# A change to a kernel

A Trainium2 kernel in Tile. Each change is traced through the code before it is run; then its result is given, and at the end why.

## The inputs

From the reference program:

~~~python
D_MODEL = 2048
BATCH = 1
SEQ = 256
DEPTH = 2
CHUNK = 64
Q_BLOCK = 128
D_MIX = D_MODEL
D_ATT = D_MIX // 2
D_SSM = D_MIX - D_ATT
N_HEADS = 8
HEAD_DV = D_ATT // N_HEADS
HEAD_DK = HEAD_DV // 2
SSM_GROUP = 16
N_GROUPS = D_SSM // SSM_GROUP
STATE = 64
N_BUCKETS = 32
MAX_DISTANCE = 128
EPS = 1e-6
NEG_INF = -1e30
D_IN = 4 * D_ATT + 2 * D_SSM
kernel_name = "hybrid_diffattn_s5_parallel_heads"
_drawn_inputs = setup_inputs
def setup_inputs(seed: int = 0) -> dict:
    key = jax.random.key(seed)
    ks = jax.random.split(key, 20)
    f32 = jnp.float32
    nrm = lambda k, shape, s: jax.random.normal(k, shape, f32) * s
    x = jax.random.normal(ks[0], (BATCH, SEQ, D_MODEL), f32)
    rel_bias = nrm(ks[1], (N_BUCKETS, N_HEADS), 0.1)
    pre_norm_g = 1.0 + nrm(ks[2], (DEPTH, D_MODEL), 0.02)
    post_norm_g = 1.0 + nrm(ks[3], (DEPTH, D_MODEL), 0.02)
    w_in = nrm(ks[4], (DEPTH, D_MODEL, D_IN), D_MODEL ** -0.5)
    lambda_q1 = nrm(ks[5], (DEPTH, HEAD_DK), 0.1)
    lambda_k1 = nrm(ks[6], (DEPTH, HEAD_DK), 0.1)
    lambda_q2 = nrm(ks[7], (DEPTH, HEAD_DK), 0.1)
    lambda_k2 = nrm(ks[8], (DEPTH, HEAD_DK), 0.1)
    subln_g = 1.0 + nrm(ks[9], (DEPTH, HEAD_DV), 0.02)
    ssm_a_re = -0.5 + nrm(ks[10], (DEPTH, N_GROUPS, STATE), 0.01)
    ssm_a_im = (math.pi * jnp.arange(STATE, dtype=f32))[None, None, :] + nrm(ks[11], (DEPTH, N_GROUPS, STATE), 0.01)
    ssm_log_dt = jax.random.uniform(ks[12], (DEPTH, N_GROUPS), f32, math.log(1e-3), math.log(1e-1))
    ssm_b_re = nrm(ks[13], (DEPTH, N_GROUPS, STATE, SSM_GROUP), (2 * SSM_GROUP) ** -0.5)
    ssm_b_im = nrm(ks[14], (DEPTH, N_GROUPS, STATE, SSM_GROUP), (2 * SSM_GROUP) ** -0.5)
    ssm_c_re = nrm(ks[15], (DEPTH, N_GROUPS, SSM_GROUP, STATE), (2 * STATE) ** -0.5)
    ssm_c_im = nrm(ks[16], (DEPTH, N_GROUPS, SSM_GROUP, STATE), (2 * STATE) ** -0.5)
    ssm_d = nrm(ks[17], (DEPTH, D_SSM), 1.0)
    w_glu = nrm(ks[18], (DEPTH, D_SSM, 2 * D_SSM), D_SSM ** -0.5)
    w_out = nrm(ks[19], (DEPTH, D_MIX, D_MODEL), D_MIX ** -0.5)
    return {"x": x, "rel_bias": rel_bias, "pre_norm_g": pre_norm_g, "post_norm_g": post_norm_g,
            "w_in": w_in, "lambda_q1": lambda_q1, "lambda_k1": lambda_k1,
            "lambda_q2": lambda_q2, "lambda_k2": lambda_k2, "subln_g": subln_g,
            "ssm_a_re": ssm_a_re, "ssm_a_im": ssm_a_im, "ssm_log_dt": ssm_log_dt,
            "ssm_b_re": ssm_b_re, "ssm_b_im": ssm_b_im, "ssm_c_re": ssm_c_re,
            "ssm_c_im": ssm_c_im, "ssm_d": ssm_d, "w_glu": w_glu, "w_out": w_out}
def setup_inputs(seed=0):
    import zlib
    import numpy as np
    out = dict(_drawn_inputs(seed))
    spreads = {}
    factors = {'subln_g': 2.802,
     'ssm_a_re': 8.0,
     'ssm_b_re': 3.039,
     'ssm_b_im': 3.097,
     'ssm_c_re': 3.063,
     'ssm_c_im': 3.01}
    for name, (base, spread) in spreads.items():
        noise = np.random.default_rng([zlib.crc32(name.encode()), seed]).standard_normal(out[name].shape)
        drawn = base * np.exp(spread * noise) if base else spread * noise
        out[name] = __import__('jax').numpy.asarray(drawn.astype(out[name].dtype))
    for name, factor in factors.items():
        out[name] = (out[name] * factor).astype(out[name].dtype)
    return out
~~~

## The kernel

This version passes the check below. Parts that the changes do not touch are left out, as marked.

~~~python
import math
from collections import deque
from contextlib import ExitStack
import concourse.bass as bass
import concourse.tile as tile
from concourse import mybir
from concourse._compat import with_exitstack
from concourse.masks import make_identity
F32 = mybir.dt.float32
F32R = mybir.dt.float32r
I32 = mybir.dt.int32
AF = mybir.ActivationFunctionType
ALU = mybir.AluOpType
AX = mybir.AxisListType
DEPTH = 2
D = 2048
HEADS = 8
NPAIR = 32
EPS = 1e-6
NK = 3.0 / 16.0
DK = math.sqrt(D)
NEG = -1e30
MAGIC = 12582912.0
SC = 70
Y0 = (80, 77)
W1 = 1
W2 = 3
TB = 38
PG = 1
CAP = 1500.0
RES = 0.0
SA = 51
SD = 2
SB = (75, 65)
SE = (2, 2)
PB = (80, 79)
PD = (1, 1)
F0 = 7
EB = 400
W3 = 4
WB = 1
LT = 6
LB = 2
SX = 144
NA = 2
TPS = ([(0, 1024), (1024, 1024)], [(0, 512), (512, 768), (1280, 768)])
WY = 2
UB = 1500
YS = (3, 3)
GELU_C = math.sqrt(2.0 / math.pi)
BUCKET_STARTS = [0, 1, 2, 3, 4, 5, 6, 7, 8, 12, 16, 23, 32, 46, 64, 91]
COL = {"q": 0, "k": 1024, "v": 2048, "za": 3072, "u": 4096, "zs": 5120}
@with_exitstack
def hybrid_trunk(ctx: ExitStack, tc, x, rel_bias, pre_norm_g, post_norm_g, w_in, lambda_q1, lambda_k1,
# ... lines 55 to 57 left out
    V, A, P, G, SY = nc.vector, nc.scalar, nc.tensor, nc.gpsimd, nc.sync
    cp = ctx.enter_context(tc.tile_pool(name="cp", bufs=1))
    rp = ctx.enter_context(tc.tile_pool(name="rp", bufs=1))
    wp = ctx.enter_context(tc.tile_pool(name="wp", bufs=5))
    sp = ctx.enter_context(tc.tile_pool(name="sp", bufs=3))
    tp = ctx.enter_context(tc.tile_pool(name="tp", bufs=3))
    t5 = ctx.enter_context(tc.tile_pool(name="t5", bufs=2))
    ty = ctx.enter_context(tc.tile_pool(name="ty", bufs=1))
    scp = ctx.enter_context(tc.tile_pool(name="sc", bufs=1))
    st = ctx.enter_context(tc.tile_pool(name="st", bufs=2))
    pa = ctx.enter_context(tc.tile_pool(name="pa", bufs=4, space=bass.MemoryType.PSUM))
    pb = ctx.enter_context(tc.tile_pool(name="pb", bufs=4, space=bass.MemoryType.PSUM))
    dp = ctx.enter_context(tc.tile_pool(name="dp", bufs=1, space=bass.MemoryType.DRAM))
    def R(i, name, dt=F32):
        return rp.tile([128, 2048], dt, tag=f"r{i}", name=name)
    def side(name):
        return pb.tile([128, 512], F32, tag="side", name=name)
    def acc(name):
        return pa.tile([128, 512], F32, tag="acc", name=name)
    def tmp(name):
        return tp.tile([128, 256], F32, tag="tmp", name=name)
    def tmp5(name):
        return t5.tile([128, 512], F32, tag="tmp5", name=name)
    load = [0.0]
    pload = [0.0]
    def tpose(o, i, idn):
        P.transpose(o, i, idn)
        pload[0] += 0.85 * i.shape[0]
    def cost(o):
        n = 1
        for d in o.shape[1:]:
            n *= d
        load[0] += 68 + n / 0.96
        return 68 + n / 0.96
    def mm4(o, l, r, start, stop):
        n, m = r.shape[-1], l.shape[-1]
        pload[0] += max(4 * n, 512) / 2.4 / (128 // max(m, 32)) * (1.0 if m > 64 else 1.7)
        mm(o, l, r, start, stop)
    def mm(o, l, r, start, stop):
        P.matmul(o, lhsT=l, rhs=r, start=start, stop=stop, skip_group_check=True)
    def tt(o, a, b, op):
        V.tensor_tensor(o, a, b, op=op)
        return cost(o)
    def mul(o, a, b):
        return tt(o, a, b, ALU.mult)
    def stt(o, a, s, b, op0, op1):
        V.scalar_tensor_tensor(out=o, in0=a, scalar=s, in1=b, op0=op0, op1=op1)
        return cost(o)
    def ts(o, a, s1, s2, op0, op1=None):
        if op1 is None:
            V.tensor_scalar(o, a, s1, None, op0=op0)
        else:
            V.tensor_scalar(o, a, s1, s2, op0=op0, op1=op1)
        return cost(o)
    def act(o, i, f, **kw):
        A.activation(out=o, in_=i, func=f, **kw)
    ident = cp.tile([128, 128], F32, name="ident")
    ones = cp.tile([128, 128], F32, name="ones")
    eye16 = cp.tile([128, 16], F32, name="eye16")
    bias = cp.tile([128, HEADS, 256], F32, name="bias")
    prm = cp.tile([128, 50], F32, name="prm")
    apow = cp.tile([128, 2, 64, 4], F32, name="apow")
    a4s = cp.tile([128, 2, 64], F32, name="a4s")
    cf = cp.tile([128, 2, 64], F32, name="cf")
    nlam = cp.tile([128, 2], F32, name="nlam")
    rbc = cp.tile([128, 256], F32, name="rbc")
    rst = cp.tile([128, 2, 2], F32, name="rst")
    ssx = cp.tile([128, 2, 5], F32, name="ssx")
    sso = cp.tile([128, 2, 5], F32, name="sso")
    t0t = cp.tile([128, 8, 64], F32, name="t0t")
    kt = cp.tile([128, 4, 2, 64], F32, name="kt")
    tabs = dp.tile([128, 3072], F32, name="tabs")
    tab = dp.tile([8, 384], F32, name="tab")
    uds = dp.tile([128, 2048], F32, name="uds")
    xsave = dp.tile([256, D], F32, name="xsave")
# ... lines 133 to 148 left out
    NCH = len(chunks)
    LAYER = NCH // DEPTH
    raw = {}
    split = {}
    def emit_dma(hs):
        if hs >= 2 * NCH:
            return
        l, seg, b = chunks[hs // 2]
        h = hs % 2
        t = wp.tile([128, 1024], F32, tag="raw", name="raw")
        raw[hs] = t
        if seg in ("u", "q", "k"):
            c0 = COL[seg] + 128 * b
            src = w_in_v[l][:, 8 * h:8 * h + 8, c0:c0 + 128]
        elif seg == "glu":
            k0, c0 = 4 * (b % 2) + 2 * h, 1024 * (1 - b // 2 % 2) + 512 * (b // 4)
            src = w_glu_v[l][:, k0:k0 + 2, c0:c0 + 512]
        elif seg == "U4":
            src = w_in_v[l][:, 4 * b + 2 * h:4 * b + 2 * h + 2, COL["u"]:COL["u"] + 512]
        elif seg == "out":
            k0, c0 = 4 * (b % 4) + 2 * h, 512 * (b // 4)
            src = w_out_v[l][:, k0:k0 + 2, c0:c0 + 512]
        else:
            k0, c0 = 4 * (b % 4) + 2 * h, COL[seg] + 512 * (b // 4)
            src = w_in_v[l][:, k0:k0 + 2, c0:c0 + 512]
        tv = t.rearrange("p (k c) -> p k c", k=src.shape[1])
        if hs == 0:
            for kk in range(2):
                SY.dma_start(out=tv[:, kk], in_=src[:, kk])
        else:
            SY.dma_start(out=tv, in_=src)
    weave = deque()
    late = {}
    urgent = deque()
    def fill(budget, force=False):
        while (budget > 0 and weave) or (urgent and (force or budget > 0)):
            if urgent:
                try:
                    budget -= next(urgent[0])
                except StopIteration:
                    urgent.popleft()
            if not weave or budget <= 0:
                continue
            try:
                budget -= next(weave[0])
            except StopIteration:
                weave.popleft()
    def emit_hi(hs, halves=False):
        if hs >= 2 * NCH:
            return
        if hs >= 2 * NCH - LT:
            hold = R((2, 3, 4, 5, 6, 8)[hs - 2 * NCH + LT], "hold", F32R)
            hi = hold[:, 0:1024]
            late[hs] = hold[:, 1024:2048]
        elif hs == 2 * LAYER - LB:
            hold = rp.tile([128, 2048], F32R, tag="U", name="hold")
            hi = hold[:, 0:1024]
            late[hs] = hold[:, 1024:2048]
        else:
            hi = sp.tile([128, 1024], F32R, tag="hi", name="hi")
        for p in range(1 + halves):
            c = slice(512 * p, 512 * p + 512) if halves else slice(0, 1024)
            act(hi[:, c], raw[hs][:, c], AF.Copy)
        split[hs] = (hi, None)
    def emit_lo(hs, budget, halves=False):
        if hs >= 2 * NCH:
            return
        src, hi = raw.pop(hs), split[hs][0]
        lo = late[hs] if hs in late else sp.tile([128, 1024], F32R, tag="lo", name="lo")
        hf = hi.bitcast(F32)
        if (weave and budget > 0) or urgent:
            budget = UB if urgent else budget
            fill(budget / 3)
            for p in range(2):
                c = slice(512 * p, 512 * p + 512)
                tt(lo[:, c], src[:, c], hf[:, c], ALU.subtract)
                fill(budget / 3)
        elif halves:
            for p in range(2):
                c = slice(512 * p, 512 * p + 512)
                tt(lo[:, c], src[:, c], hf[:, c], ALU.subtract)
        else:
            tt(lo, src, hf, ALU.subtract)
        split[hs] = (hi, lo)
    def newton_ops(o, v, n, i=0):
        y = st.tile([128, n], F32, tag=f"nwy{n}{i}", name="nwy")
        h = st.tile([128, n], F32, tag=f"nwh{n}{i}", name="nwh")
        yield ts(y.bitcast(I32), v.bitcast(I32), -0.5, float(0x5F380000), ALU.mult, ALU.add)
        yield mul(h, y, y)
        yield mul(h, h, v)
        yield stt(h, h, -10.0 / 3.0, h, ALU.add, ALU.mult)
        yield ts(v, v, 9.0 / 64.0, None, ALU.mult)
        yield stt(y, h, 5.0, y, ALU.add, ALU.mult)
        yield mul(h, y, y)
        yield mul(h, h, v)
        yield stt(o, h, -3.0, y, ALU.add, ALU.mult)
    def newton(o, v, n):
        for _ in newton_ops(o, v, n):
            pass
    S = {}
    gens = []
    starts = {}
    def at(hs, g):
        starts.setdefault(hs, []).append(g)
    waiting = {}
    def advance(g):
        waiting.pop(g, None)
        try:
            r = next(g)
            if r:
                waiting[g] = r
        except StopIteration:
            gens.remove(g)
    def run_first(hs):
        gens.extend(starts.pop(hs, []))
        for g in list(gens):
            if g not in waiting:
                advance(g)
    def run_second():
        room = 4
        again = True
        while again:
            again = False
            for g in list(gens):
                if waiting.get(g, 9) <= room:
                    room -= waiting[g]
                    advance(g)
                    again = True
    def until(key):
        while key not in S:
            yield
    def load_params():
        pt = R(7, "pt")
        SY.dma_start(out=pt[0:32, 0:128], in_=pre_norm_g.rearrange("l (k p) -> (l k) p", p=128))
        bt = R(8, "bt0")
        G.dma_start(out=pt[0:64, 128:256], in_=ssm_a_re.rearrange("l (m g) p -> (l m) (g p)", g=2))
        G.dma_start(out=pt[64:128, 128:256], in_=ssm_a_im.rearrange("l (m g) p -> (l m) (g p)", g=2))
        G.dma_start(out=pt[0:64, 256:258], in_=ssm_log_dt.rearrange("l (m g) -> (l m) g", g=2))
        G.dma_start(out=bt[0:32, 0:384], in_=onehot)
        G.dma_start(out=bt[0:32, 384:392], in_=rel_bias)
        G.dma_start(out=bt[0:16, 1408:1536], in_=ssm_d.rearrange("l (k p) -> (l k) p", p=128))
        G.dma_start(out=bt[16:18, 1408:1536], in_=subln_g)
        for i, v in enumerate((lambda_q1, lambda_k1, lambda_q2, lambda_k2)):
            G.dma_start(out=bt[0:2, 512 + 64 * i:576 + 64 * i], in_=v)
        S["pt"], S["bt0"] = pt, bt
    def params_gen():
        pt, bt = S["pt"], S["bt0"]
        V.tensor_copy(pt[0:64, 384:512].rearrange("p (g q) -> p g q", g=2),
                      pt[0:64, 256:258].unsqueeze(2).to_broadcast([64, 2, 64]))
        V.tensor_reduce(out=eye16, in_=ident.rearrange("p (a c) -> p c a", a=8), axis=AX.X, op=ALU.add)
        yield
        yield 2
        ps = side("psp")
        tpose(ps[:, 0:128], pt[:, 128:256], ident)
        tpose(ps[:, 128:192], pt[0:64, 384:512], ident[0:64, 0:64])
        mm4(ps[0:8, 192:512], bt[0:32, 384:392], bt[0:32, 0:320], True, True)
        ps2 = side("psp2")
        mm4(ps2[0:8, 0:64], bt[0:32, 384:392], bt[0:32, 320:384], True, True)
        tpose(ps2[:, 64:82], bt[0:18, 1408:1536], ident[0:18, 0:18])
        w = pt[:, 512:].rearrange("p (a c) -> p a c", c=64)
        names = {}
        def T(nm):
            names.setdefault(nm, len(names))
            return w[:, names[nm]]
        act(T("ar"), ps[:, 0:64], AF.Copy)
        act(T("ai"), ps[:, 64:128], AF.Copy)
        act(T("ld"), ps[:, 128:192], AF.Copy)
        act(bt[0:8, 1024:1344], ps[0:8, 192:512], AF.Copy)
        act(bt[0:8, 1344:1408], ps2[0:8, 0:64], AF.Copy)
        act(prm[:, 32:50], ps2[:, 64:82], AF.Copy)
        weave.append(params_ops(T, bt))
        SY.dma_start(out=tab, in_=bt[0:8, 1024:1408])
        yield from until("lam")
        yield 1
        psl = side("psl")
        mm4(psl[:, 0:2], ones[0:2], bt[0:2, 1796:1798], True, True)
        for l in range(2):
            ts(nlam[:, l:l + 1], psl[:, l:l + 1], -(0.8 - 0.6 * math.exp(-0.3 * l)), None, ALU.add)
        S["params"] = True
        while cur[0] < TB:
            yield
        SY.dma_start(out=tabs, in_=tab.rearrange("h r -> (h r)").unsqueeze(0).to_broadcast([128, 3072]))
        for _ in range(8):
            yield
        SY.dma_start(out=bias, in_=bass.AP(tensor=tabs.tensor, offset=tabs.offset + 127,
                                          ap=[[3071, 128], [384, 8], [1, 256]]))
        G.memset(bias[0:64, :, 192:256], NEG)
    def both(*gs):
        gs = list(gs)
        while gs:
            for g in list(gs):
                try:
                    yield next(g)
                except StopIteration:
                    gs.remove(g)
# ... lines 344 to 385 left out
        pr = [apow[:, 0, :, e] for e in range(4)]
# ... lines 387 to 389 left out
        def cf_ops():
            yield ts(T("nr"), pr[0], 1.0, None, ALU.subtract)
            yield mul(T("den"), T("ar"), T("ar"))
            yield mul(T("d2"), T("ai"), T("ai"))
            yield tt(T("den"), T("den"), T("d2"), ALU.add)
            V.reciprocal(out=T("den"), in_=T("den"))
            yield cost(T("den"))
            for o, p, q, op in ((0, T("nr"), pi[0], ALU.add), (1, pi[0], T("nr"), ALU.subtract)):
                yield mul(T("d2"), p, T("ar"))
                yield mul(T("d3"), q, T("ai"))
                yield tt(T("d2"), T("d2"), T("d3"), op)
                yield mul(cf[:, o], T("d2"), T("den"))
        def pow_ops():
            for e, s, o in ((1, 0, 0), (2, 1, 0), (3, 1, 1)):
                yield mul(T("p2"), pr[s], pr[o])
                yield mul(T("p3"), pi[s], pi[o])
                yield tt(pr[e], T("p2"), T("p3"), ALU.subtract)
                yield mul(T("p2"), pr[s], pi[o])
                yield mul(T("p3"), pi[s], pr[o])
                yield tt(pi[e], T("p2"), T("p3"), ALU.add)
# ... lines 410 to 414 left out
        lv = bt[0:2, 512:768].rearrange("p (a b d) -> p a b d", a=2, b=2)
        yield mul(lm, lv[:, :, 0], lv[:, :, 1])
        le = bt[0:2, 1792:1794]
        V.tensor_reduce(out=le, in_=lm, axis=AX.X, op=ALU.add)
# ... lines 419 to 423 left out
    def prep_gen(l, slots):
        K = f"{l}"
# ... lines 426 to 431 left out
        for a, src in enumerate((ssm_b_re, ssm_b_im)):
            SY.dma_start(out=bv[:, a], in_=src[l].rearrange("(m g) p c -> (g p) m c", g=2))
        cd = cn.rearrange("p (a b d q) -> p a b d q", a=2, b=8, d=2)
        for a, src in enumerate((ssm_c_re, ssm_c_im)):
            for d in range(2):
                SY.dma_start(out=cd[:, a, :, d], in_=src[l].rearrange("(b g) c p -> (g c) b p", g=8))
        for _ in range(4 if l else 6):
# ... lines 439 to 458 left out
        if l == 0:
            zb = rp.tile([128, 4096], F32, tag="big", name="zb")
# ... lines 461 to 542 left out
    def g_ops(l, ccv, tcn, gslots):
        while f"cmfree{l}" not in S:
            yield 100
        apl = [apow[:, a, 32 * l:32 * l + 32, :] for a in range(2)]
        gs = []
        for hf in range(2):
            gc = R(gslots[hf], "gc")
            gv = gc.rearrange("p (m a e c) -> p m a e c", m=16, a=2, e=4)
            ms = slice(16 * hf, 16 * hf + 16)
            cc = [ccv[:, a, ms].unsqueeze(2).to_broadcast([128, 16, 4, 16]) for a in range(2)]
            ap = [apl[a][:, ms].unsqueeze(3).to_broadcast([128, 16, 4, 16]) for a in range(2)]
# ... lines 554 to 563 left out
    def build(l, m):
        xt = S["xt"]
        pss = [side("psx")]
        pss.append(side("psx") if m == 0 else pss[0])
        for t in range(2):
            for i in range(2):
                k = 2 * m + i
                tpose(pss[i][:, 256 * i + 128 * t:256 * i + 128 * t + 128], xt[t][:, 128 * k:128 * k + 128], ident)
        for i in range(2):
            k = 2 * m + i
            act(S["hthi"][:, k], pss[i][:, 256 * i:256 * i + 256], AF.Copy, scale=pre_g[l][:, k:k + 1])
        for i in range(2):
            k = 2 * m + i
            stt(S["htlo"][:, k], pss[i][:, 256 * i:256 * i + 256], pre_g[l][:, k:k + 1],
                S["hthi"].bitcast(F32)[:, k], ALU.mult, ALU.subtract)
    def rstd_gen(l):
        xt = S["xt"]
        for n in range(4):
            for t in range(2):
                j = tmp5("junk")
                act(j, xt[t][:, 512 * n:512 * n + 512], AF.Square, accum_out=ssx[:, t, n:n + 1])
            yield
        dg = tmp("dg")
        def ops():
            v = st.tile([128, 2], F32, tag="nv", name="nv")
            V.tensor_reduce(out=v, in_=ssx, axis=AX.X, op=ALU.add)
            yield 70
            yield from newton_ops(rst[:, 0], v, 2)
            yield ts(rst[:, 1], rst[:, 0], -0.5 * NK * DK, None, ALU.mult)
            yield ts(rst[:, 0], rst[:, 0], -NK * DK, None, ALU.mult)
            for t in range(2):
                yield ts(dg[:, 128 * t:128 * t + 128], ident, rst[:, 0, t:t + 1], None, ALU.mult)
            S[f"rst{l}"] = True
        urgent.append(ops())
# ... lines 598 to 600 left out
        mm4(ps[:, 0:256], ones, dg, True, True)
        act(rbc, ps[:, 0:256], AF.Copy)
        S[f"rbc{l}"] = True
        yield
    def u_store(b0):
        cut = lambda t: t.rearrange("p (m b c) -> p m (b c)", m=4, b=8)[:, :, 64 * b0:64 * b0 + 256]
        SY.dma_start(out=cut(uds), in_=cut(S["u"]))
    def u_load(b0):
        src = uds.rearrange("(q g n) (m r) -> g m n q r", q=4, g=2, m=4)
        dst = S["U"].rearrange("p (q b) c -> p q (b c)", q=4)
        c = slice(64 * b0, 64 * b0 + 256)
        for g in range(2):
            for m in range(4):
                r = 64 * g + 16 * m
                SY.dma_start(out=dst[r:r + 16, :, c], in_=src[g, m, :, :, c])
    def toep_gen(l):
        S["t0"] = R(0, "t0").rearrange("p (j k i q c) -> p j k i q c", j=4, k=2, i=4, q=4)
# ... lines 618 to 635 left out
    def s_gen(l):
        yield from until(f"wi{l}")
        H = rp.tile([128, 2, NPAIR, 64], F32, tag="big", name="H")
        S["H"] = H
        G.memset(H[:, :, :, 0:1], 0.0)
        U = S["U"]
# ... lines 642 to 660 left out
    def scan_ops(l):
        H = S["H"]
        ar = apow[:, 0, 32 * l:32 * l + 32, 3].unsqueeze(1).to_broadcast([128, 2, 32])
        ai = a4s[:, :, 32 * l:32 * l + 32]
        for s in range(2, 64):
            t1 = scp.tile([128, 2, 32], F32, tag="sc1", name="sc1")
            t2 = scp.tile([128, 2, 32], F32, tag="sc2", name="sc2")
            yield mul(t1, H[:, :, :, s - 1], ar) + SC
            yield mul(t2, H[:, ::-1, :, s - 1], ai)
            yield tt(t1, t1, H[:, :, :, s], ALU.add) + SC
            yield tt(H[:, :, :, s], t1, t2, ALU.add) + SC
        S[f"h{l}"] = True
    def y_gen(l, j):
        H, U = S["H"], S["U"]
# ... lines 675 to 679 left out
        py = [side("psy"), side("psz")]
# ... lines 681 to 694 left out
        yt = ty.tile([128, 1024], F32, tag="y", name="y")
# ... lines 696 to 703 left out
        act(sq, sq, AF.Tanh, scale=GELU_C)
# ... lines 705 to 711 left out
        pg = side("psg")
# ... lines 713 to 715 left out
        hv = S["ghi"].rearrange("p (b c i) -> p i b c", b=8, i=4)[:, :, 2 * j:2 * j + 2]
        lv = S["glo"].rearrange("p (b c i) -> p i b c", b=8, i=4)[:, :, 2 * j:2 * j + 2]
# ... lines 718 to 721 left out
    BLK = (slice(256, 384), slice(0, 256))
    def soft_gen(l, h):
        q, k = S["q"], S["k"]
        if h == 0:
            S["att"] = R(2, "att")
            S["as"] = st.tile([128, 3, 16], F32, tag="as", name="as")
# ... lines 728 to 738 left out
        mx = st.tile([128, 4], F32, tag="mx", name="mx")
        sm = st.tile([128, 4], F32, tag="sm", name="sm")
# ... lines 741 to 751 left out
        V.reciprocal(out=rc, in_=sm.rearrange("p (m b) -> p m b", m=2))
        load[0] += 72
        cc = st.tile([128, 2], F32, tag="cc", name="cc")
# ... lines 755 to 758 left out
    def pv_gen(l, h):
# ... lines 760 to 767 left out
        wt = scp.tile([128, 384], F32, tag="wt", name="wt")
# ... lines 769 to 782 left out
        if h % 4 == 3:
            w = slice(2 * (h - 3), 2 * (h - 3) + 8)
            sc = st.tile([128, 8], F32, tag=f"scal{h // 4}", name="scal")
            lam_init = 0.8 - 0.6 * math.exp(-0.3 * l)
            def ops():
                a = st.tile([128, 8], F32, tag="a8", name="a8")
                yield mul(a, s1[:, 2, w], s1[:, 0, w])
                yield stt(a, a, 1.0 / 128, s1[:, 0, w], ALU.mult, ALU.mult)
                yield ts(a, a, EPS, None, ALU.add)
                yield from newton_ops(sc, a, 8)
                yield stt(sc, sc, -NK * (1.0 - lam_init), s1[:, 0, w], ALU.mult, ALU.mult)
                yield mul(sc.rearrange("p (h t) -> p h t", t=2), sc.rearrange("p (h t) -> p h t", t=2),
                          rst[:, 1].unsqueeze(1).to_broadcast([128, 4, 2]))
                S[f"scal{l}{h // 4}"] = sc
# ... lines 797 to 814 left out
    def evac(l, seg, b, ac):
# ... lines 816 to 822 left out
        elif seg in ("q", "k"):
            stt(S[seg][:, 256 * b:256 * b + 256], ac[0][:, 0:256], 0.125 if seg == "q" else 1.0, rbc, ALU.mult, ALU.mult)
        elif seg == "v":
            for t in range(2):
                c0 = 1024 * t + 512 * (b // 4)
                act(S["v"][:, c0:c0 + 512], ac[t], AF.Copy, scale=rst[:, 0, t:t + 1])
        elif seg in ("za", "zs"):
            th = []
            for t in range(2):
                th.append(tmp5("th"))
                act(th[t], ac[t], AF.Tanh, scale=rst[:, 1, t:t + 1])
            yield
            for t in range(2):
                c0 = 1024 * t + 512 * (b // 4)
                stt(S[seg][:, c0:c0 + 512], th[t], 1.0, ac[t], ALU.add, ALU.mult)
        elif seg == "glu":
            n = b // 4
            if b % 4 == 1:
                S["th"] = [tmp5("thg") for _ in range(2)]
                for t in range(2):
                    act(S["th"][t], ac[t], AF.Tanh, scale=0.25)
                yield
                for t in range(2):
                    c0 = 1024 * t + 512 * n
                    stt(S["th"][t], S["th"][t], 1.0, S["zs"][:, c0:c0 + 512], ALU.add, ALU.mult)
            else:
                g = S["th"]
                for t in range(2):
                    stt(g[t], ac[t], rst[:, 1, t:t + 1], g[t], ALU.mult, ALU.mult)
                yield
                for p in range(2):
# ... lines 854 to 860 left out
                    psv = ps.rearrange("p (i c) -> p i c", i=2)
                    act(S["mxhi"][:, k:k + 2], psv, AF.Copy, scale=0.25)
                    stt(S["mxlo"][:, k:k + 2], psv, 0.25, S["mxhi"].bitcast(F32)[:, k:k + 2], ALU.mult, ALU.subtract)
        elif seg == "out":
            n = b // 4
            for t in range(2):
                j = tmp5("junk")
                act(j, ac[t], AF.Square, accum_out=sso[:, t, n:n + 1])
            if n == 3:
                for t in range(2):
                    act(S["mg"][:, t, 1536:2048], ac[t], AF.Copy, scale=-NK * DK)
                return
            for t in range(2):
                stt(S["mg"][:, t, 512 * n:512 * n + 512], ac[t], -NK * DK, S["pg"][:, 512 * n:512 * n + 512], ALU.mult, ALU.mult)
        yield
    def main(hs, only=None):
        i, h = divmod(hs, 2)
        l, seg, b = chunks[i]
        hi, lo = split[hs]
        if seg == "U4":
            if i % LAYER == 0 and h == 0:
                S["acc"] = [acc(f"ac{j}") for j in range(4)]
            hv = hi.rearrange("p (k c) -> p k c", k=2)
            lv = lo.rearrange("p (k c) -> p k c", k=2)
            def one(kk, j):
                k = 4 * b + 2 * h + kk
                o = S["acc"][j][:, 0:256]
                c = slice(128 * j, 128 * j + 128)
                mm(o, hv[:, kk, c], S["hthi"][:, k], k == 0, False)
                mm(o, hv[:, kk, c], S["htlo"][:, k], False, False)
                mm(o, lv[:, kk, c], S["hthi"][:, k], False, k == 15)
            if b == 3 and h == 1:
                for j in range(4):
                    for kk in range(2):
                        one(kk, j)
            else:
                for kk in range(2):
                    for j in range(4):
                        one(kk, j)
            done = b == 3 and h == 1
        elif seg in ("u", "q", "k"):
            if h == 0:
                S["acc"] = [side("acu") if i % LAYER == 4 else acc("ac")]
            o = S["acc"][0][:, 0:256]
            hv = hi.rearrange("p (k c) -> p k c", k=8)
            lv = lo.rearrange("p (k c) -> p k c", k=8)
            for kk in range(8):
                k = 8 * h + kk
                mm(o, hv[:, kk], S["hthi"][:, k], k == 0, False)
                mm(o, hv[:, kk], S["htlo"][:, k], False, False)
                mm(o, lv[:, kk], S["hthi"][:, k], False, k == 15)
            done = h == 1
        else:
            nb = 2 if seg == "glu" else 4
            if b % nb == 0 and h == 0:
                S["acc"] = [acc("ac0"), acc("ac1")]
            hv = hi.rearrange("p (k c) -> p k c", k=2)
            lv = lo.rearrange("p (k c) -> p k c", k=2)
            if seg == "glu":
                assert f"y{l}{(2 * b + h) % 4}" in S
                ah, al = (S[n].rearrange("p (k c) -> p k c", k=8) for n in ("ghi", "glo"))
            else:
                ah, al = (S["mxhi"], S["mxlo"]) if seg == "out" else (S["hthi"], S["htlo"])
            done = b % nb == nb - 1 and h == 1
            kl = 4 * nb - 1
            if only is not None:
                done = False
                order = ((0, only), (1, only))
            else:
                order = ((0, 0), (1, 0), (0, 1), (1, 1)) if done else ((0, 0), (0, 1), (1, 0), (1, 1))
            for kk, t in order:
                k = 4 * (b % nb) + 2 * h + kk
                o = S["acc"][t]
                c = slice(128 * t, 128 * t + 128)
                mm(o, ah[:, k, c], hv[:, kk], k == 0, False)
                mm(o, ah[:, k, c], lv[:, kk], False, False)
                mm(o, al[:, k, c], hv[:, kk], False, k == kl)
        if done:
            S["done"] = evac(l, seg, b, S["acc"])
    def norm_ops(t):
        v = st.tile([128, 1], F32, tag=f"nv{t}", name="nv")
        V.tensor_reduce(out=v, in_=sso[:, t], axis=AX.X, op=ALU.add)
        yield
        yield from newton_ops(S["rs2"][:, t:t + 1], v, 1, t)
    def rowend(t):
        j = tmp5("junk")
        act(j, S["acc"][t], AF.Square, accum_out=sso[:, t, 3:4])
        act(S["mg"][:, t, 1536:2048], S["acc"][t], AF.Copy, scale=-NK * DK)
        for _ in norm_ops(t):
            pass
    def late_mg(eng, ts=(0, 1)):
        for t in ts:
            eng.tensor_tensor(S["mg"][:, t, 1536:2048], S["mg"][:, t, 1536:2048], S["pg"][:, 1536:2048], op=ALU.mult)
    def add_ops(l, t, pieces, store):
        xt, mg = S["xt"], S["mg"]
        for c0, n in pieces:
            c = slice(c0, c0 + n)
            stt(xt[t][:, c], mg[:, t, c], S["rs2"][:, t:t + 1], xt[t][:, c], ALU.mult, ALU.add)
            if store:
                dst = out[0] if l == DEPTH - 1 else xsave
                SY.dma_start(out=dst[128 * t:128 * t + 128, c], in_=xt[t][:, c])
            yield
    def residual(l, c0, n):
        for t in range(2):
            for _ in add_ops(l, t, [(c0, n)], True):
                pass
    def hooks(l, s):
# ... lines 968 to 979 left out
        if s == 96:
            S["mxhi"] = rp.tile([128, 16, 256], F32R, tag="hthi", name="mxhi")
            S["mxlo"] = rp.tile([128, 16, 256], F32R, tag="htlo", name="mxlo")
        if s == 104:
            S["pg"] = R(7, "pg")
            SY.dma_start(out=S["pg"], in_=post_norm_g[l].unsqueeze(0).to_broadcast([128, D]))
        if s == 112:
            S["mg"] = rp.tile([128, 2, D], F32, tag="big", name="mg")
        if s == 96 and l + 1 < DEPTH:
            S["prep"] = prep_gen(l + 1, (8, (8, 2), (4, 3)))
            at(cur[0], S["prep"])
        if s == 124:
            S["xt"] = [R(0, "xt0"), R(1, "xt1")]
            for t in range(2):
                src = x[0] if l == 0 else xsave
                SY.dma_start(out=S["xt"][t], in_=src[128 * t:128 * t + 128])
        if s == 11:
            S["U"] = rp.tile([128, NPAIR, 64], F32, tag="U", name="U")
# ... lines 998 to 1016 left out
        for h in range(8):
            if s == 96 + h:
                at(cur[0], attfin_gen(l, h))
    def warm(n):
        w = acc("warm")
        for _ in range(n):
            mm(w[:, 0:128], ones, ones, True, True)
    cur = [0]
    BUDS = (2250.0, 2200.0)
    BUDL = 2100.0
    with tc.manual_schedule():
        V.memset(ones, 1.0)
        make_identity(nc, ident)
        V.memset(ssx[:, :, 4:5], EPS * D)
        V.memset(sso[:, :, 4:5], EPS * D)
        S["xt"] = [R(0, "xt0"), R(1, "xt1")]
        def load_x(n):
            for t in range(2):
                SY.dma_start(out=S["xt"][t][:, 512 * n:512 * n + 512], in_=x[0, 128 * t:128 * t + 128, 512 * n:512 * n + 512])
        act(cf[:, 0, 0:2], ones[:, 0:2], AF.Tanh)
        load_params()
        load_x(0)
        emit_dma(0)
        emit_dma(1)
        load_x(1)
        emit_dma(2)
        load_x(2)
        emit_dma(3)
        emit_dma(4)
        load_x(3)
        warm(6)
        ps = side("psg")
        P.transpose(ps[:, 0:32], S["pt"][0:32, 0:128], ident[0:32, 0:32])
        act(prm[:, 0:32], ps[:, 0:32], AF.Copy)
        warm(W1)
        at(PG, params_gen())
        at(2, prep_gen(0, (3, (1, 7), (4, 8))))
        S["done"] = None
        bal = 0.0
        for hs in range(2 * NCH):
            cur[0] = hs
            i, h = divmod(hs, 2)
            l, s = divmod(hs, 2 * LAYER)
            load[0] = pload[0] = 0.0
            if s == 0:
                if S["done"] is not None:
                    for _ in S["done"]:
                        pass
                    S["done"] = None
                if l:
                    S["rs2"] = st.tile([128, 2], F32, tag="rs2", name="rs2")
                    rowend(0)
                    for _ in add_ops(l - 1, 0, [(0, 512)], False):
                        pass
                    for q in range(hs - LB, hs):
                        main(q, 1)
                S["hthi"] = rp.tile([128, 16, 256], F32R, tag="hthi", name="hthi")
                S["htlo"] = rp.tile([128, 16, 256], F32R, tag="htlo", name="htlo")
                if l:
                    S["wfree"] = True
                    for _ in range(NA):
                        advance(S["prep"])
                    warm(W3)
                    rowend(1)
                    for _ in add_ops(l - 1, 1, [(0, 256), (256, 256)], False):
                        pass
                build(l, 0)
                if not l:
                    emit_hi(0, True)
                    emit_lo(0, 0, True)
                build(l, 1)
                if l:
                    for t in range(2):
                        SY.dma_start(out=xsave[128 * t:128 * t + 128, 0:512], in_=S["xt"][t][:, 0:512])
                    residual(l - 1, 512, 256)
                else:
                    emit_hi(1)
                    emit_lo(1, 0)
                    emit_dma(5)
                    warm(W2)
            emit_dma(hs + 6)
            if S["done"] is not None:
                gens.insert(0, S["done"])
                S["done"] = None
            hooks(l, s)
            if hs + 2 not in split:
                emit_hi(hs + 2)
            if l and 1 <= s <= 3:
                residual(l - 1, 512 * s + 256, 256)
                if s == 1:
                    late_mg(V)
                if s < 3:
                    residual(l - 1, 512 * s + 512, 256)
            run_first(hs)
            bal = min(bal, CAP) + (BUDL if not l and s >= 44 else BUDS[l]) + pload[0] - load[0] - 1130
            load[0] = 0.0
            emit_lo(hs + 2, 0 if s >= SX else min(bal, EB) if s < F0 else bal - RES)
            bal -= max(0.0, load[0] - 1130)
            held = hs in late or 2 * LAYER - LB <= hs < 2 * LAYER
            main(hs, 0 if held else None)
            pload[0] = 0.0
            run_second()
            bal += pload[0]
            if s < 6:
                build(l, s + 2)
        S["rs2"] = st.tile([128, 2], F32, tag="rs2", name="rs2")
        for t in range(2):
            if t:
                for q in range(2 * NCH - LT, 2 * NCH):
                    main(q, 1)
            rowend(t)
            late_mg(G, (t,))
            for _ in add_ops(DEPTH - 1, t, TPS[t], True):
                pass
        assert not gens and not weave and not starts, (gens, weave, starts)
_INS = ["x", "rel_bias", "pre_norm_g", "post_norm_g", "w_in", "lambda_q1", "lambda_k1", "lambda_q2", "lambda_k2",
        "subln_g", "ssm_a_re", "ssm_a_im", "ssm_log_dt", "ssm_b_re", "ssm_b_im", "ssm_c_re", "ssm_c_im", "ssm_d",
        "w_glu", "w_out"]
_OUTS = [((1, 256, 2048), "float32")]
def _onehot(np):
    o = np.zeros((32, 384), np.float32)
    for r in range(383):
        rel = r - 255
        n = abs(rel)
        b = max(i for i, s in enumerate(BUCKET_STARTS) if s <= n)
        o[b + (16 if rel > 0 else 0), r] = 1.0
    return o
def kernel(**inputs):
    import numpy as _np
# ... lines 1146 to 1148 left out
    from concourse.bass_utils import run_bass_kernel_spmd as _run
    nc = _bacc.Bacc("TRN2", target_bir_lowering=False, num_devices=1)
    arrays, args = {}, []
    for name in _INS:
        a = _np.ascontiguousarray(inputs[name])
        arrays[f"in_{name}_dram"] = a
        args.append(nc.dram_tensor(f"in_{name}_dram", a.shape, _mybir.dt.from_np(a.dtype), kind="ExternalInput").ap())
    a = _onehot(_np)
    arrays["in_onehot_dram"] = a
    args.append(nc.dram_tensor("in_onehot_dram", a.shape, _mybir.dt.from_np(a.dtype), kind="ExternalInput").ap())
    for i, (shape, dtype) in enumerate(_OUTS):
        dt = _mybir.dt.from_np(_np.dtype(dtype))
        args.append(nc.dram_tensor(f"out_{i}_dram", shape, dt, kind="ExternalOutput").ap())
    with _tile.TileContext(nc) as tc:
        hybrid_trunk(tc, *args)
    r = _run(nc, [arrays], core_ids=[0])
    return r.results[0]["out_0_dram"]
~~~

## The check

Each version is built for the chip and then run in the instruction-level simulator with its race detector on. The run must end, and the outputs must be finite and agree with the reference within bounds. A version can fail by a data race, a semaphore race, a deadlock, NaN or inf, wrong values, a read of memory that it has not written, or a refusal by the build. The simulator fills memory that was never written with NaN and refuses most reads of bytes that still belong to an earlier tile. Tile gives a tile its slot at its first write; tiles of one tag take their slots in the order in which the code first writes them, while other ready work may be reordered; a deadlock over slots is found when the kernel is built.

## Change 1, to the kernel above

~~~diff
--- before.py
+++ after.py
@@ -23,8 +23,8 @@
 MAGIC = 12582912.0
 SC = 70
 Y0 = (80, 77)
-W1 = 1
-W2 = 3
+W5 = 2
+W2 = 2
 TB = 38
 PG = 1
 CAP = 1500.0
@@ -38,12 +38,12 @@
 F0 = 7
 EB = 400
 W3 = 4
-WB = 1
+WB = 2
 LT = 6
 LB = 2
 SX = 144
 NA = 2
-TPS = ([(0, 1024), (1024, 1024)], [(0, 512), (512, 768), (1280, 768)])
+TPS = ([(0, 1024), (1024, 1024)], [(0, 768), (768, 768), (1536, 512)])
 WY = 2
 UB = 1500
 YS = (3, 3)
@@ -193,7 +193,7 @@
                 budget -= next(weave[0])
             except StopIteration:
                 weave.popleft()
-    def emit_hi(hs, halves=False):
+    def emit_hi(hs, halves=False, parts=(0, 1)):
         if hs >= 2 * NCH:
             return
         if hs >= 2 * NCH - LT:
@@ -205,16 +205,17 @@
             hi = hold[:, 0:1024]
             late[hs] = hold[:, 1024:2048]
         else:
-            hi = sp.tile([128, 1024], F32R, tag="hi", name="hi")
-        for p in range(1 + halves):
+            hi = split[hs][0] if hs in split else sp.tile([128, 1024], F32R, tag="hi", name="hi")
+        for p in parts if halves else (0,):
             c = slice(512 * p, 512 * p + 512) if halves else slice(0, 1024)
             act(hi[:, c], raw[hs][:, c], AF.Copy)
         split[hs] = (hi, None)
-    def emit_lo(hs, budget, halves=False):
+    def emit_lo(hs, budget, halves=False, parts=(0, 1)):
         if hs >= 2 * NCH:
             return
-        src, hi = raw.pop(hs), split[hs][0]
-        lo = late[hs] if hs in late else sp.tile([128, 1024], F32R, tag="lo", name="lo")
+        src, (hi, lo) = raw[hs], split[hs]
+        if lo is None:
+            lo = late[hs] if hs in late else sp.tile([128, 1024], F32R, tag="lo", name="lo")
         hf = hi.bitcast(F32)
         if (weave and budget > 0) or urgent:
             budget = UB if urgent else budget
@@ -224,16 +225,27 @@
                 tt(lo[:, c], src[:, c], hf[:, c], ALU.subtract)
                 fill(budget / 3)
         elif halves:
-            for p in range(2):
+            for p in parts:
                 c = slice(512 * p, 512 * p + 512)
                 tt(lo[:, c], src[:, c], hf[:, c], ALU.subtract)
         else:
             tt(lo, src, hf, ALU.subtract)
         split[hs] = (hi, lo)
+        if parts[-1]:
+            raw.pop(hs)
     def newton_ops(o, v, n, i=0):
         y = st.tile([128, n], F32, tag=f"nwy{n}{i}", name="nwy")
         h = st.tile([128, n], F32, tag=f"nwh{n}{i}", name="nwh")
         yield ts(y.bitcast(I32), v.bitcast(I32), -0.5, float(0x5F380000), ALU.mult, ALU.add)
+        if n == 1:
+            w = st.tile([128, n], F32, tag=f"nww{i}", name="nww")
+            act(w, v, AF.Copy, scale=9.0 / 64.0)
+            yield stt(h, y, y, v, ALU.mult, ALU.mult)
+            yield stt(h, h, -10.0 / 3.0, h, ALU.add, ALU.mult)
+            yield stt(y, h, 5.0, y, ALU.add, ALU.mult)
+            yield stt(h, y, y, w, ALU.mult, ALU.mult)
+            yield stt(o, h, -3.0, y, ALU.add, ALU.mult)
+            return
         yield mul(h, y, y)
         yield mul(h, h, v)
         yield stt(h, h, -10.0 / 3.0, h, ALU.add, ALU.mult)
@@ -277,9 +289,13 @@
     def until(key):
         while key not in S:
             yield
+    def load_x(c0, n, engines=(SY, SY)):
+        for t, e in enumerate(engines):
+            e.dma_start(out=S["xt"][t][:, c0:c0 + n], in_=x[0, 128 * t:128 * t + 128, c0:c0 + n])
     def load_params():
         pt = R(7, "pt")
-        SY.dma_start(out=pt[0:32, 0:128], in_=pre_norm_g.rearrange("l (k p) -> (l k) p", p=128))
+        A.dma_start(out=pt[0:32, 0:128], in_=pre_norm_g.rearrange("l (k p) -> (l k) p", p=128))
+        load_x(0, 256, (SY, A))
         bt = R(8, "bt0")
         G.dma_start(out=pt[0:64, 128:256], in_=ssm_a_re.rearrange("l (m g) p -> (l m) (g p)", g=2))
         G.dma_start(out=pt[64:128, 128:256], in_=ssm_a_im.rearrange("l (m g) p -> (l m) (g p)", g=2))
@@ -569,6 +585,8 @@
             for i in range(2):
                 k = 2 * m + i
                 tpose(pss[i][:, 256 * i + 128 * t:256 * i + 128 * t + 128], xt[t][:, 128 * k:128 * k + 128], ident)
+            if l and not m and not t:
+                warm(W5)
         for i in range(2):
             k = 2 * m + i
             act(S["hthi"][:, k], pss[i][:, 256 * i:256 * i + 256], AF.Copy, scale=pre_g[l][:, k:k + 1])
@@ -866,37 +884,37 @@
             for t in range(2):
                 j = tmp5("junk")
                 act(j, ac[t], AF.Square, accum_out=sso[:, t, n:n + 1])
-            if n == 3:
-                for t in range(2):
-                    act(S["mg"][:, t, 1536:2048], ac[t], AF.Copy, scale=-NK * DK)
-                return
             for t in range(2):
-                stt(S["mg"][:, t, 512 * n:512 * n + 512], ac[t], -NK * DK, S["pg"][:, 512 * n:512 * n + 512], ALU.mult, ALU.mult)
-        yield
-    def main(hs, only=None):
+                scaled(t, n, ac[t])
+        yield
+    def main(hs, only=None, part=None):
         i, h = divmod(hs, 2)
         l, seg, b = chunks[i]
         hi, lo = split[hs]
         if seg == "U4":
-            if i % LAYER == 0 and h == 0:
+            if i % LAYER == 0 and h == 0 and not part:
                 S["acc"] = [acc(f"ac{j}") for j in range(4)]
             hv = hi.rearrange("p (k c) -> p k c", k=2)
             lv = lo.rearrange("p (k c) -> p k c", k=2)
-            def one(kk, j):
+            def one(kk, j, pr=None):
                 k = 4 * b + 2 * h + kk
                 o = S["acc"][j][:, 0:256]
                 c = slice(128 * j, 128 * j + 128)
-                mm(o, hv[:, kk, c], S["hthi"][:, k], k == 0, False)
-                mm(o, hv[:, kk, c], S["htlo"][:, k], False, False)
-                mm(o, lv[:, kk, c], S["hthi"][:, k], False, k == 15)
+                if pr in (None, 0):
+                    mm(o, hv[:, kk, c], S["hthi"][:, k], k == 0, False)
+                if pr in (None, 1):
+                    mm(o, hv[:, kk, c], S["htlo"][:, k], False, False)
+                if pr in (None, 2):
+                    mm(o, lv[:, kk, c], S["hthi"][:, k], False, k == 15)
             if b == 3 and h == 1:
                 for j in range(4):
                     for kk in range(2):
                         one(kk, j)
             else:
-                for kk in range(2):
-                    for j in range(4):
-                        one(kk, j)
+                for kk in range(2) if part is None else (part,):
+                    for pr in (None,) if part != 0 else range(3):
+                        for j in range(4):
+                            one(kk, j, pr)
             done = b == 3 and h == 1
         elif seg in ("u", "q", "k"):
             if h == 0:
@@ -942,15 +960,21 @@
         V.tensor_reduce(out=v, in_=sso[:, t], axis=AX.X, op=ALU.add)
         yield
         yield from newton_ops(S["rs2"][:, t:t + 1], v, 1, t)
-    def rowend(t):
+    def rowend(t, last=False):
         j = tmp5("junk")
         act(j, S["acc"][t], AF.Square, accum_out=sso[:, t, 3:4])
-        act(S["mg"][:, t, 1536:2048], S["acc"][t], AF.Copy, scale=-NK * DK)
+        if last:
+            scaled(t, 3, S["acc"][t])
+        else:
+            act(S["mg"][:, t, 1536:2048], S["acc"][t], AF.Copy, scale=-NK * DK)
         for _ in norm_ops(t):
             pass
-    def late_mg(eng, ts=(0, 1)):
-        for t in ts:
-            eng.tensor_tensor(S["mg"][:, t, 1536:2048], S["mg"][:, t, 1536:2048], S["pg"][:, 1536:2048], op=ALU.mult)
+    def scaled(t, n, ac):
+        c = slice(512 * n, 512 * n + 512)
+        stt(S["mg"][:, t, c], ac, -NK * DK, S["pg"][:, c], ALU.mult, ALU.mult)
+    def late_mg():
+        for t in range(2):
+            mul(S["mg"][:, t, 1536:2048], S["mg"][:, t, 1536:2048], S["pg"][:, 1536:2048])
     def add_ops(l, t, pieces, store):
         xt, mg = S["xt"], S["mg"]
         for c0, n in pieces:
@@ -1030,25 +1054,22 @@
         V.memset(ssx[:, :, 4:5], EPS * D)
         V.memset(sso[:, :, 4:5], EPS * D)
         S["xt"] = [R(0, "xt0"), R(1, "xt1")]
-        def load_x(n):
-            for t in range(2):
-                SY.dma_start(out=S["xt"][t][:, 512 * n:512 * n + 512], in_=x[0, 128 * t:128 * t + 128, 512 * n:512 * n + 512])
+        load_params()
         act(cf[:, 0, 0:2], ones[:, 0:2], AF.Tanh)
-        load_params()
-        load_x(0)
         emit_dma(0)
+        load_x(256, 256)
         emit_dma(1)
-        load_x(1)
+        load_x(512, 256)
         emit_dma(2)
-        load_x(2)
+        load_x(768, 256)
         emit_dma(3)
+        load_x(1024, 512)
         emit_dma(4)
-        load_x(3)
-        warm(6)
+        load_x(1536, 512)
+        warm(7)
         ps = side("psg")
         P.transpose(ps[:, 0:32], S["pt"][0:32, 0:128], ident[0:32, 0:32])
         act(prm[:, 0:32], ps[:, 0:32], AF.Copy)
-        warm(W1)
         at(PG, params_gen())
         at(2, prep_gen(0, (3, (1, 7), (4, 8))))
         S["done"] = None
@@ -1078,22 +1099,28 @@
                         advance(S["prep"])
                     warm(W3)
                     rowend(1)
+                    for _ in range(2):
+                        advance(S["prep"])
                     for _ in add_ops(l - 1, 1, [(0, 256), (256, 256)], False):
                         pass
+                if not l:
+                    emit_hi(0, True, (0,))
+                    emit_lo(0, 0, True, (0,))
                 build(l, 0)
                 if not l:
-                    emit_hi(0, True)
-                    emit_lo(0, 0, True)
+                    emit_hi(0, True, (1,))
+                    emit_lo(0, 0, True, (1,))
+                    warm(W2)
+                    main(0, part=0)
+                    emit_hi(1)
+                    emit_lo(1, 0)
                 build(l, 1)
                 if l:
                     for t in range(2):
                         SY.dma_start(out=xsave[128 * t:128 * t + 128, 0:512], in_=S["xt"][t][:, 0:512])
                     residual(l - 1, 512, 256)
                 else:
-                    emit_hi(1)
-                    emit_lo(1, 0)
                     emit_dma(5)
-                    warm(W2)
             emit_dma(hs + 6)
             if S["done"] is not None:
                 gens.insert(0, S["done"])
@@ -1104,7 +1131,7 @@
             if l and 1 <= s <= 3:
                 residual(l - 1, 512 * s + 256, 256)
                 if s == 1:
-                    late_mg(V)
+                    late_mg()
                 if s < 3:
                     residual(l - 1, 512 * s + 512, 256)
             run_first(hs)
@@ -1113,7 +1140,7 @@
             emit_lo(hs + 2, 0 if s >= SX else min(bal, EB) if s < F0 else bal - RES)
             bal -= max(0.0, load[0] - 1130)
             held = hs in late or 2 * LAYER - LB <= hs < 2 * LAYER
-            main(hs, 0 if held else None)
+            main(hs, 0 if held else None, None if hs else 1)
             pload[0] = 0.0
             run_second()
             bal += pload[0]
@@ -1124,8 +1151,7 @@
             if t:
                 for q in range(2 * NCH - LT, 2 * NCH):
                     main(q, 1)
-            rowend(t)
-            late_mg(G, (t,))
+            rowend(t, True)
             for _ in add_ops(DEPTH - 1, t, TPS[t], True):
                 pass
         assert not gens and not weave and not starts, (gens, weave, starts)
~~~

### Trace

**Step 1. The hunks in order.**
1. Constants: `W1` goes, `W5 = 2` comes, `W2` 3→2, `WB` 1→2, and `TPS[1]` is recut.
2. `emit_hi` gains `parts` and takes `hi` from `split[hs][0]` when the key exists (pool `sp`, tag `hi`).
3. `emit_lo` gains `parts`, takes `lo` from `split[hs]`, and allocates only if it is `None` (tag `lo`). `raw.pop` becomes conditional.
4. `newton_ops` gets an `n == 1` branch with tile `nww{i}` in `st`.
5. `load_x(c0, n, engines)` moves up. `load_params` issues one DMA from the scalar queue and calls `load_x(0, 256, (SY, A))`.
6. `build` adds `warm(W5)` for layer 1, m = 0, t = 0 (tag `acc`).
7. The `out` branch of `evac` uses `scaled` for every n. `main` gains `part`, and `one` gains `pr`.
8. `rowend` gains `last`; `scaled` is new; `late_mg` loses its arguments.
9. The prologue is recut into DMAs of 256 and 512 columns, with `warm(7)`.
10. At s == 0: two more `advance(S["prep"])` for layer 1. For layer 0, chunk 0 is split in halves, with `main(0, part=0)` between builds.
11. `late_mg()`, `main(hs, ..., None if hs else 1)`, and `rowend(t, True)` at the end.

**Step 2. Names and constants.** Is anything read before it is bound? `W5` is module level. `warm` is bound in the function before any `build` call, and `load_x` reads `S["xt"]`, which is set by `S["xt"] = [R(0, "xt0"), R(1, "xt1")]` just ahead of `load_params()`. The only printed use of `W1` is removed. Uses of `WB` lie in left-out lines and are not judged.
`TPS[1]` covers 0–768, 768–1536 and 1536–2048, which is 2048 columns without overlap.

**Step 3. x loading.** The column ranges are 0–256, 256–512, 512–768, 768–1024, 1024–1536 and 1536–2048, for both t. Each column is written once. `build(0, 0)` transposes columns 0–255, which the first `load_x` supplies; `build(0, 1)` needs 256–511, supplied by the second. The plain copy from the scalar queue is legal: the Trainium skill's DMA page lists ACT as an HWDGE issuer. Tile supplies the waits.

**Step 4. The two halves of chunk 0, by hand.** At hs = 0, l = 0, s = 0, `split` is empty.

- `emit_hi(0, True, (0,))`: `0 in split` is false, so `hi` is a fresh tile, H0. The loop over `parts` writes H0[:, 0:512]. The last line sets `split[0] = (H0, None)`.
- `emit_lo(0, 0, True, (0,))`: `src, (hi, lo) = raw[hs], split[hs]` gives lo = None, so `lo = sp.tile(...)` makes a tile, La. `weave` and `urgent` are both empty, since `params_gen` has not run (`run_first` comes later). The branch `elif halves` writes La[:, 0:512]. Then `split[0] = (H0, La)`. `parts[-1]` is 0, so `raw[0]` stays.
- `build(0, 0)` fills `hthi` and `htlo` for k = 0 and 1.
- `emit_hi(0, True, (1,))`: `0 in split` is true, so `hi` is H0, and H0[:, 512:1024] is written. H0 is now whole.

Does La survive this second call? The closing line of `emit_hi` is an unchanged context line, `split[hs] = (hi, None)`. It runs again and replaces `(H0, La)` by `(H0, None)`. La has no other name, so it is lost.

- `emit_lo(0, 0, True, (1,))`: the unpacking gives lo = None again. `if lo is None:` holds, and 0 is not in `late`: that dictionary gets keys only from `hs >= 2 * NCH - LT` or `hs == 2 * LAYER - LB`. So a second tile, Lb, is made with tag `lo`. The loop runs for p = 1 only and writes Lb[:, 512:1024]. Then `split[0] = (H0, Lb)` and `raw[0]` is popped.

Lb[:, 0:512] has no writer.

**Step 5. Is that half read?** `main(0, part=0)` takes `hi, lo = split[0]`, that is H0 and Lb. With `lv = lo.rearrange("p (k c) -> p k c", k=2)`, lv[:, 0] is Lb[:, 0:512]. Chunk 0 must be U4 for `part` to have its meaning; `S["acc"]` with four tiles at `i % LAYER == 0` sits in the U4 branch, which fits. The loop is kk = 0, then pr = 0, 1, 2, then j = 0..3.
pr = 0 multiplies H0's first half by hthi[:, 0] with start true, and pr = 1 does so with htlo. Both are written. At pr = 2, `mm(o, lv[:, kk, c], S["hthi"][:, k], False, k == 15)` reads Lb columns 0–127 for j = 0, up to 384–511 for j = 3. Every one of these is an unwritten byte.

Could old contents make it finite? Tag `lo` has three slots in `sp`. La takes its slot at its first write and Lb takes the next in first-write order. If Lb lands in a fresh slot, its first half was never written. If La's slot is reused after La's release, the bytes belong to an earlier tile. Either is a bad read. No later line writes that half: the call at hs = 0, `main(0, None, 1)`, only reads kk = 1.

**Step 6. Accumulation order in the split.** pr = 0 starts each of four accumulators, one per 2 KiB tile. Later matmuls add with start false, and `not part` in the allocation test is true for part 0 and false for part 1. So the four accumulators carry across. `build(0, 1)` between them writes `side` tiles only. This closes.

**Step 7. Newton for n = 1.** `stt(h, y, y, v, mult, mult)` is y·y·v; then h(h − 10/3), y(h + 5), y·y·w with w = 9v/64, and o = (h − 3)y. These are the former products. `v` is no longer overwritten, and `w` is written before its read. This closes.

**Step 8. Out segment.** Is n = 3 reached in `evac`? The last chunks are held with `only` set, so `done = False`, and `rowend` finishes them. In the last layer `scaled(t, 3, ...)` has one PSUM input, `ac`, and one SBUF input, `pg`, which VectorE allows. Layer 0 keeps the plain copy plus `late_mg()` at s = 1, before `residual` on 1536 onward. This closes.

**Step 9. Layer 1 start.** `warm(W5)` takes an `acc` tile after both rows' matmuls; four slots exist. The extra `advance(S["prep"])` calls run lines partly left out in `prep_gen`, so they are not judged.

**Step 10. Weighing.** Steps 4 and 5 give a fault fixed by Python bookkeeping, met in the very first real matmul group on every schedule: the low half of chunk 0's first 512 columns is read from a tile region that nothing wrote. NaN in `acc` would be its consequence, so the unwritten read ranks first. The forecast is a failure as a read of unwritten memory.

Verdict before the run: it reads memory that it has not written, or goes out of bounds (chance of passing: 3 in 100).

### Result

The version read memory that it had not written, or went out of bounds.

~~~text
RuntimeError: Attempt to read data for sbuf tensor lo_186 (id: 34) accessed memory that's uninitialized
~~~

## Trying a fix

Steps 4 and 5 found this fault: "lo_186 (id: 34)" fits the second `lo` tile, whose first half `main(0, part=0)` reads. A repair can keep the first tile in `split`; the closing line of `emit_hi` is where it is dropped, and no other printed place repeats the slip.

~~~diff
--- before.py
+++ after.py
@@ -210,5 +210,5 @@
             c = slice(512 * p, 512 * p + 512) if halves else slice(0, 1024)
             act(hi[:, c], raw[hs][:, c], AF.Copy)
-        split[hs] = (hi, None)
+        split[hs] = (hi, split[hs][1] if hs in split else None)
     def emit_lo(hs, budget, halves=False, parts=(0, 1)):
         if hs >= 2 * NCH:
~~~

The second `emit_hi(0, True, (1,))` now carries the first `lo` tile over, so `emit_lo` fills its other half and `main(0, part=0)` reads written columns only. One `lo` tile fewer is taken, so the three slots are under less strain. What remains is what this fault may hide: `WB = 2` and the two extra `advance(S["prep"])` calls run partly left-out code. That leaves a modest doubt; a pass is likely. Chance of passing: 87 in 100.

The patched version passed the check.

The run confirms that carrying the first tile over cures the fault. The patch adds no ordering and gives up no part of the change. `split.setdefault(hs, (hi, None))` in the same place would serve too. The run covers `WB = 2` and the extra `advance(S["prep"])` calls only as part of the whole, not alone, and the patched version was not run on a chip.

## Why change 1 failed

The rule comes from the code: every column of a `lo` tile that `main` reads must have been written before, so all the parts of one `hs` must reach the same tile. In the printed lines of the earlier passing kernel each `hs` got one `emit_hi`, before its only `emit_lo`, so the reset to `None` was harmless. By the code a chip would be harmed too: the low-part matmul would use whatever bytes the slot held, and the correction for those columns would be lost.

The trace in hindsight. Step 4 decided it, by running both `emit_hi` calls and following `split[0]`; step 5 carried the lost half to its reader. One side remark is false: step 6 says `build(0, 1)` "writes `side` tiles only", whereas it also writes `S["hthi"]` and `S["htlo"]` at k = 2 and 3; its point about the accumulators stands. Step 5 inferred that chunk 0 is `U4`, since the list of chunks is left out. The result settles step 5's doubt between unwritten bytes and an earlier tile's bytes: uninitialized. Steps 2 and 9 left `WB` and the extra `prep` advances unjudged; the patched version passes with both.

To carry over. When a helper that allocates and records a tile is split into partial calls, run the calls in order and check that a later call's record does not overwrite the handle an earlier part wrote through, so that the tile finally read has all its parts written.
